# A change to a kernel

A Trainium2 kernel in Tile. Each change is traced through the code before it is run; then its result is given, and at the end why.

## The inputs

From the reference program:

~~~python
D_MODEL = 1024
BATCH = 1
SEQ = 128
DEPTH = 2
DEC_BATCH = 1
DEC_SEQ = 256
PAST_LEN = 128
GRID_W = 64
HEAD_DIM = 64
ATT_HEADS = 8
ATT_KV = 2
WIN_HEADS = 8
WIN_KV = 2
WINDOW = 128
HG_HEADS = 4
HG_DK = 128
HG_DV = 128
BRANCH_W = 512
N_BRANCH = 3
D_FF = 2816
Q_BLOCK = 128
CHUNK = 32
ROPE_THETA = 10000.0
EPS = 1e-6
NEG_INF = -1e30
TINY = 1e-30
N_MOD = 9
ATT_Q_W = ATT_HEADS * HEAD_DIM
ATT_KV_W = ATT_KV * HEAD_DIM
WIN_Q_W = WIN_HEADS * HEAD_DIM
WIN_KV_W = WIN_KV * HEAD_DIM
HG_W = HG_HEADS * HG_DK
IN_SECTIONS = (ATT_Q_W, ATT_KV_W, ATT_KV_W, WIN_Q_W, WIN_KV_W, WIN_KV_W,
               HG_W, HG_W, HG_W, HG_W, HG_W, D_MODEL, D_MODEL, D_MODEL)
IN_W = ATT_Q_W + 2 * ATT_KV_W + WIN_Q_W + 2 * WIN_KV_W + 5 * HG_W + 3 * D_MODEL
kernel_name = 'hybrid_diffusion_prefix_trunk_step'
_drawn_inputs = setup_inputs
def setup_inputs(seed: int = 0) -> dict:
    key = jax.random.key(seed)
    ks = jax.random.split(key, 22)
    nrm = lambda k, shape, scale: jax.random.normal(k, shape, jnp.float32) * scale
    return {
        'x_prompt': nrm(ks[0], (BATCH, SEQ, D_MODEL), 1.0),
        'x_sample': nrm(ks[1], (DEC_BATCH, DEC_SEQ, D_MODEL), 1.0),
        'cache_k_attn': nrm(ks[2], (DEC_BATCH, DEPTH, PAST_LEN, ATT_KV, HEAD_DIM), 1.0),
        'cache_v_attn': nrm(ks[3], (DEC_BATCH, DEPTH, PAST_LEN, ATT_KV, HEAD_DIM), 1.0),
        'cache_k_win': nrm(ks[4], (DEC_BATCH, DEPTH, PAST_LEN, WIN_KV, HEAD_DIM), 1.0),
        'cache_v_win': nrm(ks[5], (DEC_BATCH, DEPTH, PAST_LEN, WIN_KV, HEAD_DIM), 1.0),
        'state_hgrn': nrm(ks[6], (DEC_BATCH, DEPTH, 2, HG_HEADS, HG_DK, HG_DV), 0.5),
        'c': nrm(ks[7], (DEC_BATCH, D_MODEL), 1.0),
        'c_ctx': nrm(ks[8], (D_MODEL,), 1.0),
        'w_mod': nrm(ks[9], (DEPTH, D_MODEL, N_MOD * D_MODEL), D_MODEL ** -0.5),
        'b_mod': nrm(ks[10], (DEPTH, N_MOD * D_MODEL), 0.01),
        'norm_g': 1.0 + nrm(ks[11], (DEPTH, 3, D_MODEL), 0.01),
        'w_ffn_in': nrm(ks[12], (DEPTH, 2, D_MODEL, 2 * D_FF), D_MODEL ** -0.5),
        'w_ffn_out': nrm(ks[13], (DEPTH, 2, D_FF, D_MODEL), D_FF ** -0.5),
        'w_in': nrm(ks[14], (DEPTH, D_MODEL, IN_W), D_MODEL ** -0.5),
        'qk_norm_g': 1.0 + nrm(ks[15], (DEPTH, 2, HEAD_DIM), 0.01),
        'lower_bounds': nrm(ks[16], (DEPTH, 2, HG_W), 0.1),
        'hg_norm_g': 1.0 + nrm(ks[17], (DEPTH, HG_DV), 0.01),
        'sink_logit': nrm(ks[18], (DEPTH, WIN_HEADS), 0.5),
        'w_branch': nrm(ks[19], (DEPTH, N_BRANCH, BRANCH_W, D_MODEL), BRANCH_W ** -0.5),
        'w_out': nrm(ks[20], (DEPTH, D_MODEL, D_MODEL), D_MODEL ** -0.5),
        'final_norm_g': 1.0 + nrm(ks[21], (D_MODEL,), 0.01),
    }
def setup_inputs(seed=0):
    import zlib
    import numpy as np
    out = dict(_drawn_inputs(seed))
    spreads = {}
    factors = {'cache_k_attn': 20.769,
     'cache_v_attn': 22.832,
     'state_hgrn': 30.535,
     'b_mod': 3.187,
     'norm_g': 5.679,
     'qk_norm_g': 6.212,
     'hg_norm_g': 26.188,
     'sink_logit': 8.0,
     'final_norm_g': 29.582}
    for name, (base, spread) in spreads.items():
        noise = np.random.default_rng([zlib.crc32(name.encode()), seed]).standard_normal(out[name].shape)
        drawn = base * np.exp(spread * noise) if base else spread * noise
        out[name] = jnp.asarray(drawn.astype(out[name].dtype))
    for name, factor in factors.items():
        out[name] = (out[name] * factor).astype(out[name].dtype)
    return out
~~~

## The kernel

This version passes the check below.

~~~python
from contextlib import ExitStack
import numpy as np
import concourse.bass as bass
import concourse.tile as tile
from concourse import mybir
from concourse._compat import with_exitstack
F32 = mybir.dt.float32
F32R = mybir.dt.float32r
BF16 = mybir.dt.bfloat16
U8 = mybir.dt.uint8
AF = mybir.ActivationFunctionType
ALU = mybir.AluOpType
AX = mybir.AxisListType
P = 128
D = 1024
KT = 8
NP_, NS = 128, 256
T = NP_ + NS
DEPTH = 2
DFF = 2816
FT = DFF // P
HD = 64
EPS = 1e-6
TINY = 1e-30
NEG = -1e30
CONDS = ((0, 0, NP_), (1, NP_, T))
AHEAD = 60
MMX = 320.0
NBLK = 60
NWH = 4
NWL = 4
NWR = 4
URG = 100
HGR = 2.7
ATR = 2.0
LEVELS = (1, 2, 4, 8, 16, 32, 64)
@with_exitstack
def tile_trunk(ctx: ExitStack, tc: tile.TileContext, ins: dict, outs: dict, depth=DEPTH):
    nc = tc.nc
    V, A, G, PE = nc.vector, nc.scalar, nc.gpsimd, nc.tensor
    cst = ctx.enter_context(tc.tile_pool(name="cst", bufs=1))
    blk = ctx.enter_context(tc.tile_pool(name="blk", bufs=1))
    wp = ctx.enter_context(tc.tile_pool(name="wp", bufs=1))
    sm = ctx.enter_context(tc.tile_pool(name="sm", bufs=1))
    pp = ctx.enter_context(tc.tile_pool(name="pp", bufs=1, space=bass.MemoryType.PSUM))
    uid = [0]
    def nm(s):
        uid[0] += 1
        return f"{s}_{uid[0]}"
    def block(name, dt=F32, cols=T):
        t = blk.tile([P, T + 4], dt, tag="b", bufs=NBLK, name=nm(name))
        return t[:, :cols]
    def pmain(cols=T):
        t = pp.tile([P, 512], F32, tag="pm", bufs=3, name=nm("pm"))
        return t[:, :cols]
    def pside(cols=T):
        t = pp.tile([P, 512], F32, tag="ps", bufs=5, name=nm("ps"))
        return t[:, :cols]
    def small(shape, dt=F32, tag="s"):
        n = 1
        for d in shape[1:]:
            n *= d
        t = sm.tile([P, 32], dt, tag="s", bufs=24, name=nm("sm"))[:, :n]
        if len(shape) == 3:
            t = t.rearrange("p (a b) -> p a b", a=shape[1])
        return t
    pinned = [False]
    def pin(ins):
        return tc.keep_in_program_order(ins) if pinned[0] else ins
    def mm(out, lhsT, rhs, start, stop):
        pin(PE.matmul(out, lhsT=lhsT, rhs=rhs, start=start, stop=stop))
    def flip(out, src):
        pin(PE.transpose(out, src, ident))
    last = [None]
    def load(t, src):
        last[0] = nc.sync.dma_start(t, src)
    def late(t, src):
        with tc.issue_after(last[0].ins):
            last[0] = nc.sync.dma_start(t, src)
    def const(name, shape=None):
        t = cst.tile(list(shape or ins[name].shape), F32, name="c_" + name)
        return t
    xt = [cst.tile([P, T], F32, name=f"x{k}") for k in range(KT)]
    condT = const("condT")
    load(condT, ins["condT"])
    ones = cst.tile([P, P], F32, name="ones")
    V.memset(ones, 1.0)
    onesr = cst.tile([P, P], F32R, name="onesr")
    A.copy(onesr, ones)
    epst = cst.tile([P, 1], F32, name="epst")
    V.memset(epst, EPS)
    eps64 = cst.tile([P, 1], F32, name="eps64")
    V.memset(eps64, HD * EPS)
    condS = cst.tile([P, KT, 32], F32, name="condS")
    V.memset(condS, 0.0)
    A.activation(condS[:, :, 0:2], condT, AF.Silu)
    cond = [cst.tile([P, D], F32, name=f"cond{i}") for i in range(2)]
    bmod1 = cst.tile([P, 8], F32, name="bmod1")
    ident, bdiag, sel, bd32 = const("ident"), const("bdiag"), const("sel"), const("bd32")
    bmod, normg = const("bmod"), const("normg")
    wmask, rcos, rsin = const("wmask"), const("rcos"), const("rsin")
    fng, qkg, hgg, lbraw = const("fng"), const("qkg"), const("hgg"), const("lbraw")
    masks = cst.tile([P, 5, 32], U8, name="masks")
    sinkt = cst.tile([P, DEPTH, 8], F32, name="sinkt")
    nsink = cst.tile([P, DEPTH, 8], F32, name="nsink")
    lbt = cst.tile([P, DEPTH, 8], F32, name="lbt")
    omlb = cst.tile([P, DEPTH, 8], F32, name="omlb")
    def late_constants():
        for i in range(2):
            late(cond[i], ins["cond"][i].partition_broadcast(P))
        for t, n in ((wmask, "wmask"), (rcos, "rcos"), (rsin, "rsin"), (bdiag, "bdiag"), (bd32, "bd32"), (fng, "fng"),
                     (qkg, "qkg"), (hgg, "hgg")):
            late(t, ins[n])
        late(sinkt, ins["sink"].partition_broadcast(P))
        mraw = block("mraw")[:, :320]
        late(mraw, ins["masks"].rearrange("p a b -> p (a b)"))
        yield
        for i in range(2):
            tc.keep_in_program_order(A.activation(cond[i], cond[i], AF.Silu))
        for u in range(4):
            r = slice(32 * u, 32 * u + 32)
            c = 32 * (u % 2)
            V.tensor_copy(masks[r], mraw.rearrange("p (a b) -> p a b", a=5)[r, :, c:c + 32])
        V.tensor_scalar(nsink, sinkt, -1.0, None, ALU.mult)
        yield
    def lower_bounds():
        lmx = small([P, 8])
        V.tensor_tensor(lmx, lbraw[:, 0], lbraw[:, 1], ALU.max)
        le = small([P, DEPTH, 8])
        for l in range(DEPTH):
            V.tensor_tensor(le[:, l], lbraw[:, l], lmx, ALU.subtract)
        lf = le.rearrange("p a b -> p (a b)")
        A.activation(lf, lf, AF.Exp)
        ls = small([P, 8])
        V.tensor_tensor(ls, le[:, 0], le[:, 1], ALU.add)
        V.reciprocal(ls, ls)
        for l in range(DEPTH):
            V.tensor_tensor(le[:, l], le[:, l], ls, ALU.mult)
        lc = small([P, 8])
        V.tensor_tensor(lc, le[:, 0], le[:, 1], ALU.add)
        V.tensor_tensor(lbt[:, 0], le[:, 0], le[:, 0], ALU.subtract)
        V.tensor_tensor(lbt[:, 1], lc, le[:, 0], ALU.subtract)
        V.tensor_scalar(omlb, lbt, -1.0, 1.0, ALU.mult, ALU.add)
    class Side:
        def __init__(self):
            self.tasks = []
        def add(self, gen, rate):
            self.tasks.append([gen, rate, 0.0])
            return gen
        def pump(self, us):
            for t in list(self.tasks):
                t[2] += us * t[1]
                while t[2] >= 1.0:
                    t[2] -= 1.0
                    try:
                        next(t[0])
                    except StopIteration:
                        self.tasks.remove(t)
                        break
        def finish(self, gen):
            for t in list(self.tasks):
                if t[0] is gen:
                    self.tasks.remove(t)
                    for _ in gen:
                        pass
    side = Side()
    def wraw(src, cols):
        raw = wp.tile([P, 1024], F32, tag="wr", bufs=NWR, name=nm("wr"))[:, :cols]
        load(raw, src)
        return raw
    def wchunk(src, cols, raw=None):
        if raw is None:
            raw = wraw(src, cols)
        hi = wp.tile([P, 1024], F32R, tag="wh", bufs=NWH, name=nm("wh"))[:, :cols]
        lo = wp.tile([P, 1024], F32R, tag="wl", bufs=NWL, name=nm("wl"))[:, :cols]
        with tc.high_priority(offset=AHEAD):
            A.copy(hi, raw)
            V.tensor_tensor(lo, raw, hi, ALU.subtract)
        return hi, lo
    def split(src, name):
        hi = block(name + "h", F32R)
        lo = block(name + "l", F32R)
        A.copy(hi, src)
        V.tensor_tensor(lo, src, hi, ALU.subtract)
        return hi, lo
    def mm3(out, w, x, start, stop):
        mm(out, w[0], x[0], start, False)
        mm(out, w[0], x[1], False, False)
        mm(out, w[1], x[0], False, stop)
    def wslice(c, i):
        return c[0][:, i * P:(i + 1) * P], c[1][:, i * P:(i + 1) * P]
    UN = 3 * 0.163
    def urgent():
        return tc.high_priority(offset=URG)
    modt = [cst.tile([P, 72, 2], F32, name=f"modt{l}") for l in range(depth)]
    def mod_load(l, n):
        w = wp.tile([P, D], F32, tag="wm", bufs=3, name=nm("wm"))
        late(w, ins["wmod"][l, n])
        return w
    def mod_tile(l, n, w):
        for c in range(2):
            junk = wp.tile([P, D], BF16, tag="junk", bufs=1, name=nm("junk"))
            V.tensor_tensor_reduce(junk, w, cond[c], 1.0, 0.0, ALU.mult, ALU.add,
                                   accum_out=modt[l][:, n, c:c + 1])
    def start_tile(tag):
        return wp.tile([P, 1024], F32, tag=tag, bufs=3 if tag == "wm" else NWL, name=nm("st"))
    def mod_start_load(g):
        ws = []
        for q, tag in enumerate(("wm", "tok", "wm", "wl")):
            if tag == "tok":
                w = blk.tile([P, 3, 512], F32, tag="tok", bufs=2, name=nm("st"))
                w = w.rearrange("p a b -> p (a b)")[:, 0:1024]
            else:
                w = start_tile(tag)
            load(w, ins["wst"][g, q])
            ws.append(w)
        return ws
    def mod_start(g, ws):
        p = pside(512)
        for k in range(KT):
            c = slice(32 * (k % 4), 32 * (k % 4) + 32)
            mm(p[c], condS[:, k], ws[k // 2][:, (k % 2) * 512:(k % 2 + 1) * 512], k < 4, k >= 4)
        row = wp.tile([P, 512], F32, tag="junk", bufs=1, name=nm("row"))
        A.copy(row, p)
        for t in range(4):
            mm(p[:, 2 * t:2 * t + 2], row[:, t * P:(t + 1) * P], sel, True, True)
        pv = p[:, 0:8].rearrange("p (t c) -> p t c", c=2)
        col = lambda t: t.unsqueeze(2).to_broadcast([P, 2, 2])
        sc, sh = modt[0][:, 8 + 2 * g:10 + 2 * g], modt[0][:, 2 * g:2 * g + 2]
        V.tensor_tensor(sc, pv[:, 0:2], col(bmod1[:, 2 * g:2 * g + 2]), ALU.add)
        V.tensor_tensor(sc, sc, col(normg[:, 0, 0, 2 * g:2 * g + 2]), ALU.mult)
        V.tensor_tensor(sh, pv[:, 2:4], col(bmod[:, 0, 2 * g:2 * g + 2]), ALU.add)
    def mod_finish(l, j, lo=0, n=8):
        sl = modt[l][:, 8 * j + lo:8 * j + lo + n]
        V.tensor_tensor(sl, sl, bmod[:, l, 8 * j + lo:8 * j + lo + n].unsqueeze(2).to_broadcast([P, n, 2]), ALU.add)
        if j % 3 == 1:
            V.tensor_scalar(sl, sl, 1.0, None, ALU.add)
            V.tensor_tensor(sl, sl, normg[:, l, j // 3, lo:lo + n].unsqueeze(2).to_broadcast([P, n, 2]), ALU.mult)
        elif j in (2, 8):
            V.tensor_scalar(sl, sl, 0.5, None, ALU.mult)
    def mods(*ljs):
        todo = [(l, j, n) for l, j in ljs for n in range(8)]
        pend = None
        for t in todo + [None]:
            nxt = (t, mod_load(t[0], 8 * t[1] + t[2])) if t is not None else None
            if pend is not None:
                (l, j, n), w = pend
                mod_tile(l, 8 * j + n, w)
                if n == 7:
                    mod_finish(l, j)
            pend = nxt
            yield
    def mcol(l, j, k, c):
        return modt[l][:, 8 * j + k, c:c + 1]
    def sumsq_add(state, x, pairs=False):
        sq = block("sq")
        A.activation(sq, x, AF.Square)
        n, parts = state["n"], state["parts"]
        state["n"] += 1
        if n == 0 and not pairs:
            A.activation(small([P, 1]), sq[:, 0:1], AF.Sqrt, bias=epst)
        if n % 2 == 0 if pairs else n == 0 or n == KT - 1 and state["apart"]:
            parts.append(sq)
        else:
            V.tensor_tensor(parts[-1], parts[-1], sq, ALU.add)
            if pairs and len(parts) == 2 and n < KT - 1:
                q = parts.pop()
                V.tensor_tensor(parts[0], parts[0], q, ALU.add)
    def sumsq_finish(state):
        state["ps"] = pside().rearrange("p (j f) -> p j f", j=3)
        last = len(state["parts"]) - 1
        for q, t in enumerate(state["parts"]):
            for j in range(3):
                mm(state["ps"][:, j], t[:, j * P:(j + 1) * P], ones, q + j == 0, q == last and j == 2)
    def rstd_bcast(ps_cols, n, width):
        r = small([P, n])
        A.activation(r, ps_cols, AF.Sqrt, bias=epst, scale=1.0 / width)
        V.reciprocal(r, r)
        return r
    def new_sum(apart=False):
        return {"n": 0, "xs": [], "parts": [], "apart": apart}
    def norm_scale(state):
        sumsq_finish(state)
        r = rstd_bcast(state["ps"][:, :, 0], 3, D)
        bc = pside()
        for j in range(3):
            mm(bc[:, j * P:(j + 1) * P], r[:, j:j + 1].to_broadcast([P, P]), ident, True, True)
        return bc
    def norm_scale_all(state):
        hi, lo = split(state["parts"][0], "n")
        p = pside()
        mm(p, onesr, hi, True, False)
        mm(p, onesr, lo, False, True)
        bcs = block("bcs")
        A.activation(bcs, p, AF.Sqrt, bias=epst, scale=1.0 / D)
        V.reciprocal(bcs, bcs)
        return bcs
    def norm_tile(bc, l, j, k):
        if True:
            t = block("t")
            for c, a, b in CONDS:
                V.scalar_tensor_tensor(t[:, a:b], xt[k][:, a:b], mcol(l, 3 * j + 1, k, c), bc[:, a:b],
                                       ALU.mult, ALU.mult)
            hi = block("hh", F32R)
            lo = block("hl", F32R)
            for c, a, b in CONDS:
                sh = mcol(l, 3 * j, k, c)
                A.activation(hi[:, a:b], t[:, a:b], AF.Identity, bias=sh)
                V.scalar_tensor_tensor(lo[:, a:b], t[:, a:b], sh, hi[:, a:b], ALU.add, ALU.subtract)
            return hi, lo
    def group_part(name, l, ps, xs, kp, raws=None):
        cs = [wchunk(ins[name][l, kp, e], 768, raws[2 * kp + e] if raws else None) for e in range(2)]
        for kk in range(2):
            k = 2 * kp + kk
            for e in range(2):
                for q in range(3):
                    mm3(ps[3 * e + q], wslice(cs[e], 2 * q + kk), xs[k], k == 0, k == KT - 1)
        side.pump(12 * UN)
    def group_psum(cols):
        return [pmain(cols) for _ in range(3)] + [pside(cols) for _ in range(3)]
    def first_group(name, wl, state, l, j):
        ps = group_psum(T + 2)
        group_part(name, wl, ps, state["xs"], 0)
        bcs = norm_scale_all(state)
        hs = []
        for kp in range(1, 4):
            group_part(name, wl, ps, state["xs"], kp)
            hs += [norm_tile(bcs, l, j, k) for k in range(len(hs), min(KT, 3 * kp))]
        return ps, bcs, hs
    def group_scale(p, bcs):
        b = small([P, 2])
        t = block("gs")
        with urgent():
            V.tensor_copy(b, p[:, T:T + 2])
            V.tensor_tensor(t, p[:, 0:T], bcs, ALU.mult)
        return t, b
    def residual(state, n, ps, l, j, nxt):
        with urgent():
            for c, a, b in CONDS:
                V.scalar_tensor_tensor(xt[n][:, a:b], ps[:, a:b], mcol(l, j, n, c), xt[n][:, a:b],
                                       ALU.mult, ALU.add)
        if nxt is not None:
            l2, j2 = nxt
            hi = block("xh", F32R, T + 2)
            lo = block("xl", F32R, T + 2)
            for c, a, b in CONDS:
                gs = mcol(l2, 3 * j2 + 1, n, c)
                A.activation(hi[:, a:b], xt[n][:, a:b], AF.Copy, scale=gs)
                V.scalar_tensor_tensor(lo[:, a:b], xt[n][:, a:b], gs, hi[:, a:b], ALU.mult, ALU.subtract)
            sh = modt[l2][:, 24 * j2 + n]
            A.copy(hi[:, T:T + 2], sh)
            V.tensor_tensor(lo[:, T:T + 2], sh, hi[:, T:T + 2], ALU.subtract)
            state["xs"].append((hi, lo))
        sumsq_add(state, xt[n])
    def ffn(state, l, i, nxt, mhid=(), mout=(), start=None):
        acts = []
        def finish_pair(pg, pu):
            s = block("silu")
            with urgent():
                A.activation(s, pg, AF.Silu)
                V.tensor_tensor(s, pu, s, ALU.mult)
            acts.append(split(s, "a"))
        first = 3
        if start is not None:
            ps, hs = start
            with tc.high_priority(offset=400):
                pre = [wchunk(ins["wfi"][l, i, first, w], 1024) for w in range(2)]
            for j in range(first):
                finish_pair(ps[2 * j], ps[2 * j + 1])
        else:
            ps, bcs, hs = first_group("wfg", 2 * l + i, state, l, 2 * i)
            with tc.high_priority(offset=400):
                pre = [wchunk(ins["wfi"][l, i, first, w], 1024) for w in range(2)]
            for j in range(first):
                tg, bg = group_scale(ps[2 * j], bcs)
                tu, bu = group_scale(ps[2 * j + 1], bcs)
                for c, a, b in CONDS:
                    A.activation(tg[:, a:b], tg[:, a:b], AF.Silu, bias=bg[:, c:c + 1])
                    V.scalar_tensor_tensor(tu[:, a:b], tu[:, a:b], bu[:, c:c + 1], tg[:, a:b], ALU.add, ALU.mult)
                acts.append(split(tu, "a"))
        for j in range(first, FT):
            pair = []
            for w in range(2):
                c = pre.pop(0) if pre else wchunk(ins["wfi"][l, i, j, w], 1024)
                p = pside() if j == first else pmain()
                for k in range(KT):
                    mm3(p, wslice(c, k), hs[k], k == 0, k == KT - 1)
                side.pump(8 * UN)
                pair.append(p)
            finish_pair(*pair)
            if j == first:
                if start is not None:
                    next(lc)
            if j == first:
                tm = side.add(mods(*mhid), (8 * len(mhid) + 1) / 128.0)
            elif j == FT - 2:
                side.finish(tm)
        st = new_sum(nxt is None)
        tm = side.add(mods(*mout), (8 * len(mout) + 1) / 62.0)
        for n in range(KT):
            p = pmain()
            for q, (a, b) in enumerate(((0, 8), (8, 15), (15, 22))):
                c = wchunk(ins["wfo"][l, i, n][:, a * P:b * P], (b - a) * P)
                for k in range(a, b):
                    mm3(p, wslice(c, k - a), acts[k], k == 0, k == FT - 1)
                side.pump((b - a) * UN)
            residual(st, n, p, l, 2 if i == 0 else 8, nxt)
            if n == 5:
                side.finish(tm)
        return st
    def rope(dst, src, tmp):
        sh = block("sh", cols=NS)
        V.stream_shuffle(sh, src, [(i + 16) % 32 for i in range(32)])
        V.tensor_tensor(sh, sh, rsin, ALU.mult)
        V.tensor_tensor(tmp, src, rcos, ALU.mult)
        V.tensor_tensor(dst, tmp, sh, ALU.add)
    def key_parts(keys, kp):
        res = []
        pr = block("kpr", F32R).rearrange("p (a b) -> p a b", a=3)
        pl = block("kpl", F32R).rearrange("p (a b) -> p a b", a=3)
        for g in range(2):
            kh, kl = block("kh", F32R), block("kl", F32R)
            own, oth = slice(64 * g, 64 * g + 64), slice(64 - 64 * g, 128 - 64 * g)
            for src, h, lo in ((keys, kh, kl), (kp, pr[:, g], pl[:, g])):
                A.copy(h[own], src[own])
                A.copy(h[oth], src[own])
                V.tensor_tensor(lo[own], src[own], h[own], ALU.subtract)
                V.tensor_tensor(lo[oth], src[own], h[own], ALU.subtract)
            res.append((kh, kl, pr[:, g], pl[:, g]))
        return res
    def query_parts(qt, hf):
        st = block("qst", F32R)
        own, oth = slice(64 * hf, 64 * hf + 64), slice(64 - 64 * hf, 128 - 64 * hf)
        A.copy(st[own], qt[own])
        V.tensor_tensor(st[oth], qt[own], st[own], ALU.subtract)
        return st
    def scores(l, win, j, hf, st, ks, rq):
        hidx = 4 * hf + j
        kh, kl, ph, pl = ks[hf]
        s0 = pside(512)
        s1 = pside(384)
        regs = (s0[:, 384:512], s0[:, 0:384], s1)
        for b, (h, lo) in ((1, (kh, kl)), (0, (ph, pl)), (2, (kh, kl))):
            mm(regs[b], st[:, b * P:(b + 1) * P], h, True, False)
            mm(regs[b], st[:, b * P:(b + 1) * P], lo, False, True)
        if win:
            V.tensor_tensor(s0[:, 256:384], s0[:, 256:384], wmask[:, 0], ALU.add)
            V.tensor_tensor(s1[:, 128:256], s1[:, 128:256], wmask[:, 1], ALU.add)
        rm = small([P, 3])
        for b in range(3):
            V.tensor_reduce(rm[:, b:b + 1], regs[b], AX.X, ALU.max)
        if win:
            V.tensor_scalar(rm, rm, -0.125, nsink[:, l, hidx:hidx + 1], ALU.mult, ALU.min)
        else:
            V.scalar_tensor_tensor(rm, rm, -1.0, rq[:, :, hf], ALU.mult, ALU.mult)
        su = small([P, 3])
        pt = wp.tile([P, 1024], F32, tag="wm", bufs=3, name=nm("p"))
        pb = (pt[:, 768:896], pt[:, 0:384], pt[:, 384:768])
        for b in range(3):
            A.activation(pb[b], regs[b], AF.Exp, bias=rm[:, b:b + 1],
                         scale=0.125 if win else rq[:, b, hf:hf + 1], accum_out=su[:, b:b + 1])
        if win:
            es = small([P, 3])
            A.activation(es, rm, AF.Exp, bias=sinkt[:, l, hidx:hidx + 1])
            V.tensor_tensor(su, su, es, ALU.add)
        V.reciprocal(su, su)
        for b in range(3):
            V.tensor_scalar(pb[b], pb[b], su[:, b:b + 1], None, ALU.mult)
        return pb
    def turn(pb):
        t0 = pside(512)
        t1 = pside(384)
        for kt in range(3):
            for b in range(2):
                dst = (t0[:, (2 * kt + b) * P:(2 * kt + b + 1) * P] if kt < 2 else t1[:, b * P:(b + 1) * P])
                PE.transpose(dst, pb[1 + b][:, kt * P:(kt + 1) * P], ident)
        PE.transpose(t1[:, 256:384], pb[0], ident)
        pt = [block("pt", cols=256), block("pt", cols=256), block("pt")]
        A.copy(pt[0], t0[:, 0:256])
        A.copy(pt[1], t0[:, 256:512])
        V.tensor_copy(pt[2], t1)
        return pt
    def weigh(pts, vs):
        o = pside()
        hv = (slice(0, 64), slice(64, 128))
        for kt in range(3):
            for hf in range(2):
                mm(o[hv[hf], P:T], vs[kt][:, hv[hf]], pts[hf][kt][:, 0:256], kt == 0, kt == 2)
        for hf in range(2):
            mm(o[hv[hf], 0:P], vs[3][:, hv[hf]], pts[hf][2][:, 256:384], True, True)
        return o
    def attn_task(specs):
        work = [(sp, j, hf) for sp in specs for j in range(4) for hf in range(2)]
        parts = {}
        def prepare(w):
            if w < len(work):
                sp, j, hf = work[w]
                ks = key_parts(*sp[3]) if j + hf == 0 else parts[w - 1][1]
                parts[w] = (query_parts(sp[2][j], hf), ks)
        pend = None
        pts = []
        prepare(0)
        yield
        ready = None
        for w in range(len(work) + 2):
            pb = None
            if w < len(work):
                (l, win, qts, kk, rqs, vs, dest), j, hf = work[w]
                st, ks = parts[w]
                prepare(w + 1)
                pb = scores(l, win, j, hf, st, ks, rqs[j])
                yield
            if ready is not None:
                (sp, j, hf), p0 = ready
                sp[6][j] = split(weigh(p0, sp[5]), "o")
                ready = None
            if pend is not None:
                w0, p0 = pend
                pts.append(turn(p0))
                if w0[2] == 1:
                    ready, pts = (w0, pts), []
                yield
            pend = (work[w], pb) if w < len(work) else None
    def hg_head(l, hd, raws, hv, tails):
        rq, rf, rb = raws
        def gates(z, d):
            c = d * 4 + hd
            k = block("k")
            A.activation(k, z, AF.Sigmoid, scale=-1.0)
            A.activation(z, z, AF.Sigmoid)
            V.tensor_scalar(z, z, omlb[:, l, c:c + 1], lbt[:, l, c:c + 1], ALU.mult, ALU.add)
            V.tensor_scalar(z, z, TINY, None, ALU.max)
            V.tensor_scalar(k, k, omlb[:, l, c:c + 1], None, ALU.mult)
            return z, k
        q = block("q")
        A.activation(q, rq, AF.Sigmoid)
        V.tensor_tensor(q, q, rq, ALU.mult)
        ff, kf = gates(rf, 0)
        fb, kb = gates(rb, 1)
        kd = block("kd")
        V.tensor_tensor(kd, kf, kb, ALU.add)
        qaf = block("qaf")
        V.tensor_tensor(qaf, q, ff, ALU.mult)
        yield
        qb = block("qb")
        V.tensor_tensor(qb, q, fb, ALU.mult)
        qa = [qaf, qb]
        state = [[ff, fb]]
        a1 = block("a1", cols=96).rearrange("p (j t) -> p j t", j=3)
        am = block("am").rearrange("p (j t) -> p j t", j=3)
        def halves(t, half, h):
            return t.rearrange("p (n two h) -> p n two h", two=2, h=h)[:, :T // (2 * h), half]
        def level(h):
            nb = T // (2 * h)
            v = lambda t, half: halves(t, half, h)
            qs, ks = block("qs"), block("ks")
            A.copy(v(qs, 0), v(qa[1], 0))
            A.copy(v(qs, 1), v(qa[0], 1))
            A.copy(v(ks, 0), v(kf, 0))
            A.copy(v(ks, 1), v(kb, 1))
            tots = state[-1]
            def tv(d, half):
                return tots[d][:, :2 * nb].rearrange("p (n two) -> p n two", two=2)[:, :, half]
            def tb(d, half):
                return tv(d, half).unsqueeze(2).to_broadcast([P, nb, h])
            V.tensor_tensor(v(qa[0], 1), v(qa[0], 1), tb(0, 0), ALU.mult)
            V.tensor_tensor(v(kf, 0), v(kf, 0), tb(0, 1), ALU.mult)
            V.tensor_tensor(v(qa[1], 0), v(qa[1], 0), tb(1, 1), ALU.mult)
            V.tensor_tensor(v(kb, 1), v(kb, 1), tb(1, 0), ALU.mult)
            nt = []
            for d in range(2):
                t = block("tot", cols=nb) if h < 16 else small([P, nb])
                V.tensor_tensor(t, tv(d, 0), tv(d, 1), ALU.mult)
                nt.append(t)
            state.append(nt)
            return ks, qs
        def in32(pairs):
            out = pside(96 * len(pairs))
            for i, (ka, qq) in enumerate(pairs):
                for j in range(3):
                    for u in range(4):
                        c = slice(j * P + 32 * u, j * P + 32 * u + 32)
                        mm(out[32 * u:32 * u + 32, 96 * i + 32 * j:96 * i + 32 * j + 32], ka[:, c], qq[:, c],
                           True, True)
            return [out[:, 96 * i:96 * i + 96] for i in range(len(pairs))]
        def merge(pd, m):
            mk = masks[:, m:m + 1].to_broadcast([P, 3, 32])
            V.copy_predicated(a1, mk, pd.rearrange("p (j t) -> p j t", j=3))
        todo = [(kd, q), level(1)]
        yield
        todo.append(level(2))
        yield
        p4 = level(4)
        yield
        pd = in32(todo)
        A.copy(a1.rearrange("p j t -> p (j t)"), pd[0])
        merge(pd[1], 0)
        merge(pd[2], 1)
        todo = [p4, level(8)]
        yield
        todo.append(level(16))
        yield
        k32, q32 = level(32)
        yield
        pd = in32(todo)
        for i in range(3):
            merge(pd[i], 2 + i)
        k64, q64 = level(64)
        yield
        yield
        tots = state[-1]
        pd = pside().rearrange("p (j t) -> p j t", j=3)
        for j in range(3):
            for u in range(4):
                cs = slice(j * P + 32 * u, j * P + 32 * u + 32)
                ct = slice(j * P + 32 * (u ^ 1), j * P + 32 * (u ^ 1) + 32)
                mm(pd[32 * u:32 * u + 32, j, 32 * (u ^ 1):32 * (u ^ 1) + 32], k32[:, cs], q32[:, ct], True, True)
        for j in range(3):
            for u in range(2):
                cs = slice(j * P + 64 * u, j * P + 64 * u + 64)
                ct = slice(j * P + 64 * (1 - u), j * P + 64 * (1 - u) + 64)
                mm(pd[64 * u:64 * u + 64, j, 64 * (1 - u):64 * (1 - u) + 64], k64[:, cs], q64[:, ct], True, True)
        for u in range(4):
            r = slice(32 * u, 32 * u + 32)
            o = slice(32 * (u ^ 1), 32 * (u ^ 1) + 32)
            V.tensor_copy(am[r, :, r], a1[r])
            A.copy(am[r, :, o], pd[r, :, o])
        for u in range(2):
            r = slice(64 * u, 64 * u + 64)
            o = slice(64 - 64 * u, P - 64 * u)
            A.copy(am[r, :, o], pd[r, :, o])
        pd = pside(512)
        mm(pd[:, 0:P], kf[:, P:2 * P], qa[0][:, 2 * P:T], True, True)
        mm(pd[:, P:2 * P], kb[:, 2 * P:T], qa[1][:, P:2 * P], True, True)
        flip(pd[:, 2 * P:3 * P], kf[:, 0:P])
        flip(pd[:, 3 * P:4 * P], kb[:, 0:P])
        am2, kt = block("am2", cols=256), block("kt", cols=256)
        A.copy(am2, pd[:, 0:256])
        A.copy(kt, pd[:, 256:512])
        V.tensor_scalar(qa[0][:, 2 * P:T], qa[0][:, 2 * P:T], tots[0][:, 1:2], None, ALU.mult)
        V.tensor_scalar(qa[1][:, P:2 * P], qa[1][:, P:2 * P], tots[1][:, 2:3], None, ALU.mult)
        s0 = block("s0", cols=256)
        nc.sync.dma_start(s0, ins["s0"][l, hd])
        yield
        yield
        pst = pside(256)
        for d in range(2):
            mm(pst[:, d * P:(d + 1) * P], kt[:, d * P:(d + 1) * P], hv[hd][:, 0], True, True)
        so = block("so", cols=256)
        V.tensor_copy(so, pst)
        for d in range(2):
            G.dma_start(outs["st"][l, d, hd], so[:, d * P:(d + 1) * P])
        po = pside()
        b0, b1, b2 = (slice(j * P, (j + 1) * P) for j in range(3))
        for dst, terms in (
            (b0, ((am[:, 0], hv[hd][:, 0]),)),
            (b1, ((qa[0][:, b1], s0[:, 0:P]), (qa[1][:, b1], s0[:, P:256]), (am[:, 1], hv[hd][:, 1]),
                  (am2[:, b1], hv[hd][:, 2]))),
            (b2, ((qa[0][:, b2], s0[:, 0:P]), (qa[1][:, b2], s0[:, P:256]), (am[:, 2], hv[hd][:, 2]),
                  (am2[:, b0], hv[hd][:, 1]))),
        ):
            for q_, (lh, rh) in enumerate(terms):
                mm(po[:, dst], lh, rh, q_ == 0, q_ == len(terms) - 1)
        sq = block("sq")
        for j in range(3):
            A.activation(sq[:, j * P:(j + 1) * P], po[:, j * P:(j + 1) * P], AF.Square,
                         accum_out=tails["sum"][:, hd, j:j + 1])
        ot = block("ot")
        V.tensor_copy(ot, po)
        tails["o"].append(ot)
        yield
    def hg_task(l, raws, rg, hv, dest):
        tails = {"sum": small([P, 4, 3]), "o": []}
        heads = [hg_head(l, hd, raws[hd], hv, tails) for hd in range(4)]
        for step in range(3 * 8 + 13):
            for hd, head in enumerate(heads):
                if 8 * hd <= step:
                    next(head, None)
            yield
        sg = rg.rearrange("p a b -> p (a b)")
        for j in range(4):
            s = block("sg")
            A.activation(s, sg[:, j * T:(j + 1) * T], AF.Sigmoid)
            V.tensor_tensor(sg[:, j * T:(j + 1) * T], sg[:, j * T:(j + 1) * T], s, ALU.mult)
        r = tails["sum"]
        rf = r.rearrange("p a b -> p (a b)")
        A.activation(rf, rf, AF.Sqrt, bias=epst, scale=1.0 / P)
        V.reciprocal(rf, rf)
        def gated(hd):
            ot = tails["o"][hd]
            for j in range(3):
                c = slice(j * P, (j + 1) * P)
                V.scalar_tensor_tensor(ot[:, c], ot[:, c], r[:, hd, j:j + 1], rg[:, j, hd * P:(hd + 1) * P],
                                       ALU.mult, ALU.mult)
            return ot
        ots = []
        for hd in range(4):
            ots.append(gated(hd))
            if hd % 2:
                yield
        yield
        ps = [pside() for _ in range(4)]
        for hd in range(4):
            for j in range(3):
                flip(ps[hd][:, j * P:(j + 1) * P], ots[hd][:, j * P:(j + 1) * P])
        for hd in range(4):
            hi, lo = block("ogh", F32R), block("ogl", F32R)
            A.activation(hi, ps[hd], AF.Copy, scale=hgg[:, l:l + 1])
            V.scalar_tensor_tensor(lo, ps[hd], hgg[:, l:l + 1], hi, ALU.mult, ALU.subtract)
            dest[hd] = (hi, lo)
        yield
    def mixer(state, l, mmix=()):
        def tile1(t):
            c = wchunk(ins["win"][l, t], 1024)
            p = pmain()
            for k in range(KT):
                mm3(p, wslice(c, k), hs[k], k == 0, k == KT - 1)
            side.pump(8 * UN)
            return p
        ck = cst.tile([P, 2, P], F32, tag="ck", bufs=1, name=nm("ck"))
        late(ck, ins["ckT"][l])
        cv = cst.tile([P, 2, P], F32, tag="cv", bufs=1, name=nm("cv"))
        late(cv, ins["cv"][l])
        keysA, keysC = block("keysA"), block("keysC")
        V.tensor_copy(keysA[:, 0:P], ck[:, 0])
        V.tensor_copy(keysC[:, 0:P], ck[:, 1])
        def sum_heads(x):
            sq = block("sq")
            A.activation(sq, x, AF.Square)
            pn = pside()
            for j in range(3):
                mm(pn[:, j * P:(j + 1) * P], sq[:, j * P:(j + 1) * P], bdiag, True, True)
            return pn.rearrange("p (j h f) -> p j h f", j=3, h=2)[:, :, :, 0]
        def norm_k(x, g):
            pn = sum_heads(x)
            xs = block("qk")
            A.activation(xs, x, AF.Copy, scale=g)
            r = small([P, 3, 2])
            A.activation(r, pn, AF.Sqrt, bias=epst, scale=1.0 / HD)
            V.reciprocal(r, r)
            rb = block("rb")
            V.tensor_copy(rb.rearrange("p (j h f) -> p j h f", j=3, h=2), r.unsqueeze(3).to_broadcast([P, 3, 2, HD]))
            bc = pside()
            for j in range(3):
                mm(bc[:, j * P:(j + 1) * P], rb[:, j * P:(j + 1) * P], ident, True, True)
            V.tensor_tensor(xs, xs, bc, ALU.mult)
            return xs
        def q_norms(xs):
            p = pside()
            for j, x in enumerate(xs):
                sq = block("sq")
                A.activation(sq, x, AF.Square)
                mm(p[32 * j:32 * j + 32], bd32, sq, True, True)
            rt = block("rt")
            A.activation(rt, p, AF.Sqrt, bias=eps64)
            yield
            pt = pside()
            for j in range(3):
                PE.transpose(pt[:, j * P:(j + 1) * P], rt[:, j * P:(j + 1) * P], ident)
            r = small([P, 24])
            rv = r.rearrange("p (b j h) -> p b j h", b=3, j=4)
            for b in range(3):
                V.reciprocal(rv[:, b], pt[:, b * P:(b + 1) * P].rearrange("p (j f) -> p j f", j=4)[:, :, 0:2])
            rqA.extend(rv[:, :, j] for j in range(4))
        def q_rope(ps):
            xs = block("qk")
            A.copy(xs[:, 0:P], ps[:, 0:P])
            tmp = block("tmp", cols=NS)
            rope(xs[:, P:T], ps[:, P:T], tmp)
            return xs
        qA, qC = [], []
        gq, gk = qkg[:, l, 0:1], qkg[:, l, 1:2]
        pk, bcs, hs = first_group("wig", l, state, l, 1)
        with tc.high_priority(offset=400):
            pre = [wchunk(ins["wvv"][l, q], 1024) for q in range(2)]
        pk = [group_scale(p, bcs) for p in pk]
        def shifted(tb):
            t, bb = tb
            for c, a, b in CONDS:
                A.activation(t[:, a:b], t[:, a:b], AF.Identity, bias=bb[:, c:c + 1])
            return t
        kv, rqA = {}, []
        def prepare():
            ka = norm_k(shifted(pk[0]), gk)
            yield
            wk = shifted(pk[1])
            kv["a"], kv["c"] = ka, block("kc", cols=P)
            tmp = block("tmp", cols=NS)
            rope(keysA[:, P:T], ka[:, P:T], tmp)
            G.dma_start(outs["kA"][l], ka[:, 0:P])
            A.copy(kv["c"], wk[:, 0:P])
            G.dma_start(outs["kC"][l], kv["c"])
            yield
            tmp = block("tmp", cols=NS)
            rope(keysC[:, P:T], wk[:, P:T], tmp)
            yield
            xs = [shifted(p) for p in pk[2:]]
            yield
            yield from q_norms(xs)
            for x in xs:
                V.tensor_scalar(x, x, gq, None, ALU.mult)
                tmp = block("tmp", cols=NS)
                rope(x[:, P:T], x[:, P:T], tmp)
                qA.append(x)
                yield
        tP = side.add(prepare(), 1 / 2.0)
        tm = side.add(mods(*mmix), (8 * len(mmix) + 1) / MMX)
        pv = pside(512)
        pv = [pv[:, 0:256], pv[:, 256:512], pside(256)]
        for j in range(3):
            for k in range(KT):
                c, kk = pre[k // 4], k % 4
                w = (c[0][:, kk * 256:(kk + 1) * 256], c[1][:, kk * 256:(kk + 1) * 256])
                hj = (hs[k][0][:, j * P:(j + 1) * P], hs[k][1][:, j * P:(j + 1) * P])
                mm(pv[j], hj[0], w[0], k == 0, False)
                mm(pv[j], hj[0], w[1], False, False)
                mm(pv[j], hj[1], w[0], False, k == KT - 1)
            side.pump(24 * 0.109)
        vt = []
        for j in range(3):
            t = block("vt", cols=256)
            with urgent():
                A.copy(t, pv[j])
            vt.append(t)
        G.dma_start(outs["vA"][l], vt[0][:, 0:P])
        G.dma_start(outs["vC"][l], vt[0][:, P:256])
        vA = [cv[:, 0], vt[1][:, 0:P], vt[2][:, 0:P], vt[0][:, 0:P]]
        vC = [cv[:, 1], vt[1][:, P:256], vt[2][:, P:256], vt[0][:, P:256]]
        oA, oB, oC = [None] * 4, [None] * 4, [None] * 4
        for t in range(6, 10):
            qC.append(q_rope(tile1(t)))
        side.finish(tP)
        tA = side.add(attn_task([(l, False, qA, (keysA, kv["a"][:, 0:P]), rqA, vA, oA),
                                 (l, True, qC, (keysC, kv["c"]), [None] * 4, vC, oC)]), 1 / ATR)
        def by_token(name):
            ph = [pmain(512) for _ in range(3)]
            for q in range(4):
                c = wchunk(ins[name][l, q], 1024)
                for kk in range(2):
                    k = 2 * q + kk
                    w = (c[0][:, kk * 512:(kk + 1) * 512], c[1][:, kk * 512:(kk + 1) * 512])
                    for j in range(3):
                        hj = (hs[k][0][:, j * P:(j + 1) * P], hs[k][1][:, j * P:(j + 1) * P])
                        mm(ph[j], hj[0], w[0], k == 0, False)
                        mm(ph[j], hj[0], w[1], False, False)
                        mm(ph[j], hj[1], w[0], False, k == KT - 1)
                side.pump(6 * 3 * 0.216)
            t = blk.tile([P, 3, 512], F32, tag="tok", bufs=2, name=nm(name))
            with urgent():
                A.copy(t[:, 0], ph[0])
                V.tensor_copy(t[:, 1], ph[1])
                A.copy(t[:, 2], ph[2])
            return t
        hvt = by_token("whi")
        hv = [hvt[:, :, hd * P:(hd + 1) * P] for hd in range(4)]
        raws = []
        for hd in range(4):
            rr = []
            for q, t in enumerate((10, 14, 18)):
                p = tile1(t + hd)
                r = block("raw")
                with urgent():
                    if (q + hd) % 2 == 0:
                        A.copy(r, p)
                    else:
                        V.tensor_copy(r, p)
                rr.append(r)
            raws.append(rr)
        rg = by_token("whg")
        side.finish(tA)
        tB = side.add(hg_task(l, raws, rg, hv, oB), 1 / HGR)
        pinned[0] = True
        def gate(t):
            p = tile1(t)
            s = block("gate")
            with urgent():
                A.activation(s, p, AF.Sigmoid)
            return s
        def branch(b, o, half):
            for q in range(2):
                c = [wchunk(ins["wbr"][l, b, 4 * half + 2 * q + e // 2], 512) for e in (0, 2)]
                for e in range(2):
                    n = 4 * half + 2 * q + e
                    p = pmain()
                    for k in range(4):
                        mm3(p, wslice(c[e], k), o[k], k == 0, k == 3)
                    side.pump(4 * UN)
                    yield n, p
        mg = []
        for half in range(2):
            g = [gate(22 + 4 * half + t) for t in range(4)]
            for n, p in branch(0, oA, half):
                g1 = g[n % 4]
                with urgent():
                    V.tensor_tensor(g1, g1, p, ALU.mult)
                mg.append(g1)
        for half in range(2):
            g = [gate(38 + 4 * half + t) for t in range(4)]
            for n, p in branch(2, oC, half):
                g1 = g[n % 4]
                with urgent():
                    V.tensor_tensor(g1, g1, p, ALU.mult)
                V.tensor_tensor(mg[n], mg[n], g1, ALU.add)
        ms = [None] * 8
        gb = [gate(30 + t) for t in range(8)]
        side.finish(tB)
        pinned[0] = False
        for half in range(2):
            for n, p in branch(1, oB, half):
                with urgent():
                    V.tensor_tensor(gb[n], gb[n], p, ALU.mult)
                V.tensor_tensor(mg[n], mg[n], gb[n], ALU.add)
                ms[n] = split(mg[n], "m")
        st = new_sum()
        side.finish(tm)
        for n in range(KT):
            c = wchunk(ins["wout"][l, n], 1024)
            p = pmain()
            for k in range(KT):
                mm3(p, wslice(c, k), ms[k], k == 0, k == KT - 1)
            side.pump(8 * UN)
            residual(st, n, p, l, 5, (l, 2))
        return st
    load(lbraw, ins["lbraw"])
    lower_bounds()
    A.activation(small([P, 1]), epst, AF.Sqrt)
    ws = [mod_start_load(0)]
    for t, n in ((sel, "sel"), (bmod, "bmod"), (normg, "normg")):
        load(t, ins[n])
    V.tensor_scalar(bmod1, bmod[:, 0, 8:16], 1.0, None, ALU.add)
    st = new_sum()
    for k in range(KT):
        load(xt[k], ins["xT"][:, k])
    load(ident, ins["ident"])
    raws = []
    def raw_loads(g):
        raws.extend(wraw(ins["wfg"][0, g, e], 768) for e in range(2))
    raw_loads(0)
    mod_start(0, ws[0])
    for k in range(KT):
        sumsq_add(st, xt[k])
    bc = norm_scale_all(st)
    ps = group_psum(T)
    hs = []
    for g in range(4):
        if g < 3:
            ws.append(mod_start_load(g + 1))
            raw_loads(g + 1)
        hs += [norm_tile(bc, 0, 0, 2 * g + e) for e in range(2)]
        if g < 3:
            mod_start(g + 1, ws[g + 1])
        group_part("wfg", 0, ps, hs, g, raws)
    lc = late_constants()
    next(lc)
    for l in range(depth):
        end = l + 1 == depth
        st = ffn(st, l, 0, (l, 1), [(l, 4), (l, 3), (l, 2 if l == 0 else 5)],
                 [(l, 7), (l, 6)], (ps, hs) if l == 0 else None)
        st = mixer(st, l, [(l, 5)] if l == 0 else [])
        st = ffn(st, l, 1, None if end else (l + 1, 0), [(l, 8)] + ([] if end else [(l + 1, 1), (l + 1, 0)]),
                 [] if end else [(l + 1, 2)])
    bc = norm_scale(st)
    for k in range(KT):
        t = block("y")
        V.scalar_tensor_tensor(t, xt[k], fng[:, k:k + 1], bc, ALU.mult, ALU.mult)
        nc.sync.dma_start(outs["y"][:, k], t)
_SEC = (512, 128, 128, 512, 128, 128, 512, 512, 512, 512, 512, 1024, 1024, 1024)
_HP = [0, 4, 1, 5, 2, 6, 3, 7]
def _layout(inp):
    c_ = np.ascontiguousarray
    f = {k: np.asarray(v) for k, v in inp.items()}
    a = {}
    x = np.concatenate([f["x_prompt"][0], f["x_sample"][0]], axis=0)
    a["xT"] = c_(x.T.reshape(KT, P, T).transpose(1, 0, 2))
    a["cond"] = np.stack([f["c_ctx"], f["c"][0]])
    a["wmod"] = c_(f["w_mod"].reshape(DEPTH, D, 72, P).transpose(0, 2, 3, 1))
    a["condT"] = c_(a["cond"].reshape(2, KT, P).transpose(2, 1, 0))
    w = f["w_mod"][0, :, :2 * D].reshape(4, 2, P, 2, 4, 256)[:, :, :, ::-1]
    a["wst"] = c_(w.transpose(4, 0, 2, 1, 3, 5).reshape(4, 4, P, 1024))
    a["bmod"] = c_(f["b_mod"].reshape(DEPTH, 72, P).transpose(2, 0, 1))
    a["normg"] = c_(f["norm_g"].reshape(DEPTH, 3, KT, P).transpose(3, 0, 1, 2))
    a["fng"] = c_(f["final_norm_g"].reshape(KT, P).T)
    g = f["qk_norm_g"].transpose(2, 0, 1)
    a["qkg"] = c_(np.concatenate([g, g], axis=0))
    a["hgg"] = c_(f["hg_norm_g"].T)
    a["lbraw"] = c_(f["lower_bounds"].reshape(DEPTH, 8, P).transpose(2, 0, 1))
    a["sink"] = c_(f["sink_logit"])
    w = f["w_ffn_in"].reshape(DEPTH, 2, KT, P, 2, FT, P)
    a["wfi"] = c_(w.transpose(0, 1, 5, 4, 3, 2, 6).reshape(DEPTH, 2, FT, 2, P, KT * P))
    group = lambda t: c_(t.reshape(t.shape[0], 4, 2, P, 2, 3, P).transpose(0, 1, 4, 3, 5, 2, 6)
                         .reshape(t.shape[0], 4, 2, P, 768))
    gu = f["w_ffn_in"].reshape(2 * DEPTH, D, 2, FT, P)[:, :, :, :3]
    a["wfg"] = group(c_(gu.transpose(0, 1, 3, 2, 4)).reshape(2 * DEPTH, D, 768))
    w = f["w_ffn_out"].reshape(DEPTH, 2, FT, P, KT, P)
    a["wfo"] = c_(w.transpose(0, 1, 4, 3, 2, 5).reshape(DEPTH, 2, KT, P, FT * P))
    off = np.cumsum((0,) + _SEC)
    sec = [f["w_in"][:, :, off[i]:off[i + 1]] for i in range(len(_SEC))]
    heads = lambda t, ax: np.take(t.reshape(t.shape[:ax] + (8, HD) + t.shape[ax + 1:]), _HP, axis=ax).reshape(t.shape)
    (aq, ak, av, wq, wk, wv, hq, zf, zb, hi, hg, ga, gb, gc) = sec
    a["wig"] = group(np.concatenate([ak, wk, heads(aq, 2)], axis=2))
    w = np.concatenate([heads(aq, 2), ak, wk, heads(wq, 2), hq, zf, zb, ga, gb, gc], axis=2)
    a["win"] = c_(w.reshape(DEPTH, KT, P, 46, P).transpose(0, 3, 2, 1, 4).reshape(DEPTH, 46, P, KT * P))
    w = np.concatenate([av, wv], axis=2)
    a["wvv"] = c_(w.reshape(DEPTH, 2, 4, P, 256).transpose(0, 1, 3, 2, 4).reshape(DEPTH, 2, P, 1024))
    a["whi"], a["whg"] = (c_(t.reshape(DEPTH, 4, 2, P, 512).transpose(0, 1, 3, 2, 4).reshape(DEPTH, 4, P, 1024))
                          for t in (hi, hg))
    wb = f["w_branch"]
    w = np.stack([heads(wb[:, 0], 1), wb[:, 1], heads(wb[:, 2], 1)], axis=1)
    a["wbr"] = c_(w.reshape(DEPTH, 3, 4, P, KT, P).transpose(0, 1, 4, 3, 2, 5).reshape(DEPTH, 3, KT, P, 512))
    a["wout"] = c_(f["w_out"].reshape(DEPTH, KT, P, KT, P).transpose(0, 3, 2, 1, 4).reshape(DEPTH, KT, P, 1024))
    ck = [f[n][0].reshape(DEPTH, P, P).transpose(0, 2, 1) for n in ("cache_k_attn", "cache_k_win")]
    a["ckT"] = c_(np.stack(ck, axis=2))
    cv = [f[n][0].reshape(DEPTH, P, P) for n in ("cache_v_attn", "cache_v_win")]
    a["cv"] = c_(np.stack(cv, axis=2))
    a["s0"] = c_(f["state_hgrn"][0].transpose(0, 2, 3, 1, 4).reshape(DEPTH, 4, P, 256))
    a["ident"] = np.eye(P, dtype=np.float32)
    i = np.arange(P)
    a["sel"] = c_((i[:, None] % 32 == i[None, :2]).astype(np.float32))
    a["bd32"] = (i[:, None] // HD == i[None, :32]).astype(np.float32)
    a["bdiag"] = (i[:, None] // HD == i[None, :] // HD).astype(np.float32)
    x = (i[:, None] % 64) ^ i[None, :64]
    a["masks"] = c_(np.stack([(x >= h) & (x < e) for h, e in ((1, 2), (2, 4), (4, 8), (8, 16), (16, 64))], axis=1)
                    .astype(np.float32))
    m0 = np.where(i[None, :] <= i[:, None], 0.0, 8 * NEG)
    m1 = np.where(i[:, None] <= i[None, :], 0.0, 8 * NEG)
    a["wmask"] = c_(np.stack([m0, m1], axis=1).astype(np.float32))
    inv = np.float32(10000.0) ** (-np.arange(0, 32, 2, dtype=np.float32) / np.float32(32))
    t = np.arange(NS)
    ang = [(t // 64).astype(np.float32)[:, None] * inv, (t % 64).astype(np.float32)[:, None] * inv]
    cos = [np.cos(v).T for v in ang]
    sin = [np.sin(v).T for v in ang]
    a["rcos"] = c_(np.concatenate([cos[0], cos[0], cos[1], cos[1]] * 2, axis=0).astype(np.float32))
    a["rsin"] = c_(np.concatenate([-sin[0], sin[0], -sin[1], sin[1]] * 2, axis=0).astype(np.float32))
    return a
_OUTS = {
    "y": (P, KT, T),
    "kA": (DEPTH, P, P), "kC": (DEPTH, P, P),
    "vA": (DEPTH, P, P), "vC": (DEPTH, P, P),
    "st": (DEPTH, 2, 4, P, P),
}
def kernel(**inputs):
    import concourse.bacc as bacc
    from concourse.bass_utils import run_bass_kernel_spmd
    lay = _layout(inputs)
    nc = bacc.Bacc("TRN2", target_bir_lowering=False, num_devices=1)
    arrays, ins, outs = {}, {}, {}
    for n, v in lay.items():
        arrays["in_" + n] = v
        ins[n] = nc.dram_tensor("in_" + n, v.shape, mybir.dt.from_np(v.dtype), kind="ExternalInput").ap()
    for n, s in _OUTS.items():
        outs[n] = nc.dram_tensor("out_" + n, s, F32, kind="ExternalOutput").ap()
    with tile.TileContext(nc) as tc:
        tile_trunk(tc, ins, outs)
    r = run_bass_kernel_spmd(nc, [arrays], core_ids=[0]).results[0]
    y = r["out_y"].transpose(1, 0, 2).reshape(D, T).T
    k = [r["out_" + n].reshape(DEPTH, 2, HD, NP_).transpose(0, 3, 1, 2)[None] for n in ("kA", "kC")]
    v = [r["out_" + n].reshape(1, DEPTH, NP_, 2, HD) for n in ("vA", "vC")]
    return (y[:NP_][None], y[NP_:][None], k[0], v[0], k[1], v[1], r["out_st"][None])
~~~

## The check

Each version is built for the chip and then run in the instruction-level simulator with its race detector on. The run must end, and the outputs must be finite and agree with the reference within bounds. A version can fail by a data race, a semaphore race, a deadlock, NaN or inf, wrong values, a read of memory that it has not written, or a refusal by the build. The simulator fills memory that was never written with NaN and refuses most reads of bytes that still belong to an earlier tile. Tile gives a tile its slot at its first write; tiles of one tag take their slots in the order in which the code first writes them, while other ready work may be reordered; a deadlock over slots is found when the kernel is built.

## Change 1, to the kernel above

~~~diff
--- before.py
+++ after.py
@@ -31,7 +31,7 @@
 NWL = 4
 NWR = 4
 URG = 100
-HGR = 2.7
+HGR = 2.4
 ATR = 2.0
 LEVELS = (1, 2, 4, 8, 16, 32, 64)
 @with_exitstack
@@ -602,10 +602,13 @@
         yield
         k32, q32 = level(32)
         yield
+        yield
         pd = in32(todo)
         for i in range(3):
             merge(pd[i], 2 + i)
         k64, q64 = level(64)
+        yield
+        yield
         yield
         yield
         tots = state[-1]
@@ -643,6 +646,8 @@
         nc.sync.dma_start(s0, ins["s0"][l, hd])
         yield
         yield
+        yield
+        yield
         pst = pside(256)
         for d in range(2):
             mm(pst[:, d * P:(d + 1) * P], kt[:, d * P:(d + 1) * P], hv[hd][:, 0], True, True)
@@ -672,7 +677,7 @@
     def hg_task(l, raws, rg, hv, dest):
         tails = {"sum": small([P, 4, 3]), "o": []}
         heads = [hg_head(l, hd, raws[hd], hv, tails) for hd in range(4)]
-        for step in range(3 * 8 + 13):
+        for step in range(3 * 8 + 18):
             for hd, head in enumerate(heads):
                 if 8 * hd <= step:
                     next(head, None)
~~~

### Trace

1. Hunks, in order.
 - `HGR` 2.7→2.4: `hg_task` takes one step per 2.4 us pumped.
 - `hg_head`: one more `yield` after `level(32)`, two after `level(64)`. No new tiles; tag "b" tiles (60 slots) live longer.
 - Two more `yield`s after the `s0` DMA; same tag, `s0`, `kt`, `am`, `am2` live longer.
 - `range(3 * 8 + 13)`→`+ 18`.

2. Do all heads still finish? Yields rise from 12 to 17. Head 3 starts at step 24, so call 17 falls at step 40, and the loop runs to 41. Every `tails["o"].append(ot)` occurs before `gated`.

3. Does the task outrun its window? It was 41 yields × 2.7 = 110.7 us; it is 46 × 2.4 = 110.4 us. Main work up to `side.finish(tB)` pumps about 125 us, so the end stays inside `gb`.

4. Do PSUM tiles now span a yield? `pd = in32(todo)` and its merges share one call, as do `pst`, `po` and their readers. None spans. "s" tiles held longer are the `level(32)` and `level(64)` totals, two at a time per head against 24 slots. That closes too.

5. New call map: 5 = first `in32` + `level(8)`; 7 = `level(32)`; 9 = second `in32` + `level(64)`; 13 = `am`, `am2`, `kt`, `s0`; 17 = `pst`, `po`. Head h makes call c at step 8h+c−1. Previously head 0 reached its last call at step 11; now it does at step 16, beside head 1's call 9.

6. Where do steps fall in the main code? A gate pumps 3.912 us, a branch tile 1.956. Cumulative: gates 1–4 end at 15.65, branch tiles at 23.47, gate 5 at 27.38, gate 6 at 31.296, gate 7 at 35.2, gate 8 at 39.1, fifth branch tile at 41.08. Step 12 needs 31.2, so it is in gate 6's pump. Step 16 needs 40.8, so it is in the fifth branch tile's pump, after that tile's `mm3` calls.

7. Does tag "b" fit at step 12? Main holds `hs` 16, `oA` 8, `oC` 8, `mg` 4 and gate 5's `s` 1: 37. Raws of heads 2 and 3: 6. Head 0 after call 13: `qaf`, `qb`, `am`, `am2`, `kt`, `s0`: 6. Head 1 in call 5, its `in32` reads done: `kf`, `kb`, `qaf`, `qb`, `a1`, the `level(4)` pair, two `level(4)` totals, the new `qs`, `ks`: 11. Sum 60. The next write is `t = block("tot", cols=nb) if h < 16`, the 61st tile.

8. Program-order excess alone is no proof: readers may run ahead and free slots. At steps 9–11 the count also passes 60, but head 0's call-13 matmuls and head 1's `in32` need only gates 5 and 6 before them on PE. They free the `level(32)`/`level(64)` operands, `kf`, `kb` and six of head 1's tiles. Step 7's sum already credits those.

9. Can anything free a slot at the 61st?
 - Head 0's six wait for call 17's `pst` and `po`.
 - The `level(4)` pair waits for head 1's call 9, also step 16.
 - `level(4)` totals are freed only by the blocked product itself and the product after it.
 - `oA` waits for the eighth branch tile, `oC` and `hs` for later work.
 - Raws of head 2 start being read at step 16, into new "b" tiles.

10. Can PE reach call 17 anyway? `pinned[0] = True` keeps matmuls in program order: gates 7 and 8, the fifth branch tile, then call 17. "pm" has `bufs=3`. Gates 6, 7 and 8 fill it, as gate 6 is emptied only by `A.activation(s, p, AF.Sigmoid)`, whose `s` is a later "b" tile than the blocked total. The branch tile's `p` needs a fourth slot and waits on gate 6. Cycle: total → call 17 → branch `p` → gate 6's `s` → behind the total.

11. Does the same reading condemn the old version? There call 12 of head 0 fell at 32.4 us, in gate 7's pump, with only gates 6 and 7 ahead of it on PE; two "pm" slots suffice and six blocks come free. It does not close a cycle.

12. The remaining data flow is unchanged, so no value or race fault competes. The slot cycle is independent of run timing; `urgent()` cannot break it, because the sigmoid's tile follows in tag order. Forecast: the build finds a deadlock over "b" and "pm".

Verdict before the run: it deadlocks (chance of passing: 8 in 100).

### Result

The version deadlocked.

~~~text
DeadlockException: Deadlock detected!
Tile tot_1112_5680 (needed by I-5681, InstTensorTensor from kernel.py::573) is waiting for a slot of tag 'b' of pool 'blk' (bufs=60); all of that tag's slots are held by a1_1085_5511, am2_1106_5622, am_1017_5132, gate_1007_5090, gate_1026_5161, gate_1035_5208, gate_1049_5309, gate_1095_5541, hh_568_3065, hh_571_3074, hh_574_3083, hh_583_3140, hh_586_3149, hh_589_3158, hh_598_3215, hh_601_3224, hl_569_3066, hl_572_3075, hl_575_3084, hl_584_3141, hl_587_3150, hl_590_3159, hl_599_3216, hl_602_3225, k_1076_5461, k_1077_5467, ks_1101_5575, ks_1111_5671, kt_1107_5623, oh_744_3901, oh_779_4060, oh_82 [cut]
Tile pm_1139_5792 (needed by I-5793, InstMatmult from kernel.py::71) is waiting for a slot of tag 'pm' of pool 'pp' (bufs=3); all of that tag's slots are held by pm_1099_5549, pm_1118_5692, pm_1127_5739.
Tile wh_1179_5996 (needed by I-5998, InstTensorCopy from kernel.py::177) is waiting for a slot of tag 'wh' of pool 'wp' (bufs=4); all of that tag's slots are held by wh_1134_5782, wh_1137_5788, wh_1160_5924, wh_1163_5930.
Tile wr_1242_6378 (needed by I-6379, InstDMACopy from kernel.py::76) is waiting for a slot of tag 'wr' of pool 'wp' (bufs=4); all of that tag's slots are held by wr_1178_5994, wr_1197_6137, wr_1206_6184, wr_1215_6231.
If the tiles on a line above must be live at the same time, raise bufs= for their tag or give some of them another tag.
  line 1057, in kernel: with tile.TileContext(nc) as tc:
~~~

## Trying a fix

Step 10 found it: tot_1112_5680 is the blocked total, pm_1099, pm_1118 and pm_1127 are gates 6 to 8, and pm_1139 is the fifth branch tile. A repair must put head 0's last call before that tile; dropping one `yield` after the `s0` DMA suffices.

~~~diff
--- before.py
+++ after.py
@@ -648,5 +648,4 @@
         yield
         yield
-        yield
         pst = pside(256)
         for d in range(2):
~~~

Head 0's last call moves to step 15, at 38.4 us, inside gate 8's pump, which ends at 39.12. Only gates 6, 7 and 8 precede its matmuls, so three "pm" slots suffice and six blocks come free. The count then reaches 61 only while `so` and `sq` pass through, and both drain alone. At step 17 the in-place branch products let PE run on and free `oA`. The risk is an uncounted tile, since slack is nearly nil. Chance of passing: 84 in 100.

The patched version passed the check.

The run confirms that dropping one `yield` breaks the cycle; it was not on a chip. The patch cures the fault for the check and gives up one of the two `yield`s added after the `s0` DMA; the rest of the change stays. "must" is too strong: a larger `NBLK` is another place, its space uncounted. "reaches 61 only while" is false: at the first `tot` of step 17, before `oA` is credited, 40 + 1 + 9 + 11 + 3 = 64.

## Why change 1 failed

The rule is the check's own: slots of a tag are given at first writes, in code order. With the limits from `bufs=`, when every slot of a full tag can be freed only behind a pinned matmul, no further tile of that tag may be needed before that matmul's own PSUM slot can be had. Before the change, the shorter call map put head 0's last call ahead of the fifth branch tile, so running ahead on PE could free its six blocks.

On a chip. The build stops while the instructions are being ordered, so no program exists and nothing reaches a chip.

The trace in hindsight. The forecast was right. Step 10 decided it: its claim that "Gates 6, 7 and 8 fill it" is the message's "pm" line, and step 7's 61st tile is its `tot`. Recounted, these hold: 12 and 17 yields per head, 41 and 46 for the task, the pump sums and the sum of 60.

Step 8's doubt, whether running ahead could free a slot, is settled by the message. The "b" list is cut, so the full sixty rest on the count. The patched version passed, so the check found no second fault in the part of the change that stays.

To carry over. When yields or a pump rate move an interleaved task in a kernel whose matmuls are pinned, place each step in its pump, count the tag's live tiles there, and check whether the matmul that frees them sits behind one that has to wait for the slot of a PSUM tile whose drain needs a later tile of that tag.
